# A change to a kernel

A Trainium2 kernel in Tile. Each change is traced through the code before it is run; then its result is given, and at the end why.

## The inputs

From the reference program:

~~~python
D_MODEL = 2048
BATCH = 1
SEQ = 256
DEPTH = 1
CHUNK = 64
CONV_W = 3
D_CONV = D_MODEL
N_HEADS = 16
N_KV_HEADS = 4
HEAD_DIM = 128
GROUP = N_HEADS // N_KV_HEADS
D_ATTN = N_HEADS * HEAD_DIM
D_KV = N_KV_HEADS * HEAD_DIM
IDX_HEADS = 16
IDX_DIM = 64
IDX_W_SCALE = (IDX_HEADS * IDX_DIM) ** -0.5
TOPK_MAX = 256
Q_BLOCK = 128
D_FF = 5632
ALPHA = (2.0 * DEPTH) ** 0.25
BETA = (8.0 * DEPTH) ** -0.25
LN_EPS = 1e-5
N_MOD = 6
_IN_SIZES = (D_CONV, D_CONV, D_CONV,
             D_ATTN, D_KV, D_KV,
             IDX_HEADS * IDX_DIM, IDX_DIM, IDX_HEADS,
             D_MODEL, D_MODEL)
D_IN = sum(_IN_SIZES)
kernel_name = "hybrid_shortconv_dsa_convffn_deepnorm_adaln"
_first_inputs = setup_inputs
_narrow_inputs = setup_inputs
~~~

The reference program's inputs, by name, type and shape:

~~~text
x: float32 [1, 256, 2048]
c: float32 [1, 2048]
w_cond: float32 [1, 2048, 12288]
b_cond: float32 [1, 12288]
w_in: float32 [1, 2048, 14416]
conv_a: float32 [1, 3, 2048]
idx_kn_g: float32 [1, 64]
idx_kn_b: float32 [1, 64]
w_a: float32 [1, 2048, 2048]
w_b: float32 [1, 2048, 2048]
w_o: float32 [1, 2048, 2048]
ln1_g: float32 [1, 2048]
ln1_b: float32 [1, 2048]
w_up: float32 [1, 2048, 11264]
conv_f: float32 [1, 3, 5632]
w_down: float32 [1, 5632, 2048]
ln2_g: float32 [1, 2048]
ln2_b: float32 [1, 2048]
~~~

## The kernel

This version passes the check below. Parts that the changes do not touch are left out, as marked.

~~~python
from contextlib import ExitStack
import numpy as np
import concourse.bass as bass
import concourse.tile as tile
from concourse import mybir
from concourse._compat import with_exitstack
from concourse.masks import make_identity
F32 = mybir.dt.float32
F32R = mybir.dt.float32r
AF = mybir.ActivationFunctionType
ALU = mybir.AluOpType
AX = mybir.AxisListType
P = 128
D = 2048
S = 256
KB = D // P
NT = S // P
G4 = 4
DFF = 5632
NFF = DFF // P
FF1 = 24
HEADS, KVH, HD = 16, 4, 128
IH, IDIM = 16, 64
TOPK = 64
CHUNK = 64
EPS = 1e-5
ALPHA = 2.0 ** 0.25
LOGIT_SCALE = HD ** -0.5
IDX_SCALE = (IH * IDIM) ** -0.5
NEG = -3.0e38
TAKEN = -3.3e38
OFF = -1.0e37
NSEG = 16
SEGS = ((0, 2, 4, 10, 512), (2, 4, 0, 10, 512), (0, 4, 10, 16, 512), (4, 8, 0, 16, 512),
        (8, 16, 0, 8, 256), (8, 12, 8, 16, 512), (12, 16, 8, 16, 512))
AHEAD = 3
LOADS = 4
SMALL_BLOCKS = 6
SMALL = 10
C_B, C_C, C_H, C_Q, C_K, C_V, C_QI, C_KI, C_GA, C_GB = (
    0, 2048, 4096, 6144, 8192, 8704, 9216, 10240, 10320, 12368)
class Step:
    def __init__(self, src, mm, after, width, cond, hold, by_hand):
        self.src, self.mm, self.after, self.width = src, mm, after, width
        self.cond, self.hold, self.by_hand = cond, hold, by_hand
        self.r = self.w = None
class Load:
    def __init__(self, src, width, use, small=False):
        self.src, self.width, self.use, self.small = src, width, use, small
@with_exitstack
def hybrid_block(ctx: ExitStack, tc: tile.TileContext, t, out):
    nc = tc.nc
    PSUM = bass.MemoryType.PSUM
    const = ctx.enter_context(tc.tile_pool(name="const", bufs=1))
    wts = ctx.enter_context(tc.tile_pool(name="wts", bufs=1))
    acts = ctx.enter_context(tc.tile_pool(name="acts", bufs=1))
    tmp = ctx.enter_context(tc.tile_pool(name="tmp", bufs=1))
    psum = ctx.enter_context(tc.tile_pool(name="psum", bufs=1, space=PSUM))
    stream = []
    def step(src, mm=None, after=None, width=D, cond=0.0, hold=None, by_hand=False):
        s = Step(src, mm, after, width, cond, hold, by_hand)
        stream.append(s)
        return s
    def do(f, *a):
        stream.append(lambda: f(*a))
    def mark():
        m = object()
        stream.append(m)
        return m
    def row(ap, n0, n):
        return bass.AP(tensor=ap.tensor, offset=ap.offset + n0, ap=[[0, P], [1, n]])
    def act(name, dt=F32):
        return acts.tile([P, G4, S], dt, tag="act", bufs=25, name=name)
    def rows_tile(name):
        return acts.tile([P, NT, 512], F32, tag="act", bufs=25, name=name)
    def t1k(name):
        return tmp.tile([P, S], F32, tag="t1k", bufs=5, name=name)
    def bank(name):
        return psum.tile([P, 512], F32, tag="mm", bufs=5, name=name)
    def abank(name):
        return psum.tile([P, 512], F32, tag="at", bufs=3, name=name)
    def raw(src, width=D):
        r = wts.tile([P, D], F32, tag="raw", bufs=LOADS, name="raw")
        nc.sync.dma_start(r[:, :width], src)
        return r
    def upper(s, r):
        n = s.width
        hi = wts.tile([P, D], F32R, tag="hi", bufs=4, name="hi")
        nc.scalar.copy(hi[:, :n], r[:, :n])
        s.r, s.w = r, (hi,)
    def lower(s):
        n, r, (hi,) = s.width, s.r, s.w
        lo = wts.tile([P, D], F32R, tag="lo", bufs=4, name="lo")
        nc.vector.tensor_sub(lo[:, :n], r[:, :n], hi[:, :n].bitcast(F32))
        s.w = hi, lo
    def split(hi, lo, x):
        nc.scalar.copy(hi, x)
        nc.vector.tensor_sub(lo, x, hi.bitcast(F32))
    class Split:
        def __init__(self, name):
            self.name, self.tiles = name, []
        def pair(self, b):
            if b // 2 == len(self.tiles):
                self.tiles.append(acts.tile([P, 2, 2, S], F32R, tag="act", bufs=25, name=f"{self.name}{b}"))
            return self.tiles[b // 2]
        def parts(self, b):
            x = self.pair(b)
            return x[:, b % 2, 0, :], x[:, b % 2, 1, :]
        def both(self, b):
            return self.pair(b)[:, b % 2].rearrange("p a b -> p (a b)")
    def wstat(ps, w, x, m=P):
        hi, lo = w
        for k in range(KB):
            wh, wl = hi[:, k * m:(k + 1) * m], lo[:, k * m:(k + 1) * m]
            nc.tensor.matmul(ps, wh, x.both(k), start=k == 0, stop=k == KB - 1, skip_group_check=True)
            nc.tensor.matmul(ps[:, :S], wl, x.parts(k)[0], start=False, stop=k == KB - 1, skip_group_check=True)
    def total(dst, ps):
        nc.scalar.copy(dst, ps[:, S:])
        yield 2
        nc.vector.tensor_add(dst, dst, ps[:, :S])
    def xstat(ps, w, x, b0, n, first=False, last=False):
        s = slice(n * P, (n + 1) * P)
        hi, lo = w
        for i in range(G4):
            xh, xl = x.parts(b0 + i)
            o = slice(i * 512, (i + 1) * 512)
            a, z = first and i == 0, last and i == G4 - 1
            nc.tensor.matmul(ps, xh[:, s], hi[:, o], start=a, stop=False, skip_group_check=True)
            nc.tensor.matmul(ps, xh[:, s], lo[:, o], start=False, stop=False, skip_group_check=True)
            nc.tensor.matmul(ps, xl[:, s], hi[:, o], start=False, stop=z, skip_group_check=True)
    def xstat_halves(pair, w, x, b0, n, first=False, last=False):
        s = slice(n * P, (n + 1) * P)
        hi, lo = w
        for c, ps in enumerate(pair):
# ... lines 135 to 142 left out
            if last:
                yield c
    def row_of(cols, dst, g0=0):
        for g, x in enumerate(dst, g0):
            ps = abank("row")
            for i in range(4):
                k = 4 * g + i
                nc.tensor.transpose(ps[:, i * P:(i + 1) * P], cols[:, k:k + 1].to_broadcast([P, P]), ident)
            nc.scalar.copy(x, ps)
    def flat(x):
        return x.rearrange("p a b -> p (a b)")
    ends_, sides = [], []
    def spawn(work, threads=sides):
        threads.append([work, 1])
    def beside(work, *a):
        do(lambda: spawn(work(*a)))
    def hop(phase):
        for threads in (ends_, sides):
            for th in list(threads):
                if th[1] == phase:
                    try:
                        th[1] = next(th[0])
                    except StopIteration:
                        threads.remove(th)
    def drain():
        while ends_ or sides:
            for phase in (1, 2, 3):
                hop(phase)
    const_mhalf = const.tile([P, 1], F32)
    c_col = const.tile([P, KB], F32)
    ident = const.tile([P, P], F32)
    c_b = tmp.tile([P, D], F32, tag="row", name="c_b")
    bcond = const.tile([P, 6, KB], F32)
    mod = const.tile([P, 6, KB], F32)
    half_sums = const.tile([P, 2, 2], F32)
    conv_a = const.tile([P, KB, 3], F32)
    conv_f = const.tile([P, NFF, 3], F32)
    ln1 = const.tile([P, 2, KB], F32)
    idx_gb = const.tile([P, 2, 2], F32)
    mhalf = const_mhalf
    def dot(p, k):
        def use(r):
            nc.vector.scalar_tensor_tensor(
                r, r, 1.0, c_b, op0=ALU.mult, op1=ALU.mult, accum_out=mod[:, p, k:k + 1])
            if p > 1 and k == KB - 1:
                nc.vector.tensor_add(mod[:, p], mod[:, p], bcond[:, p])
        return Load(t["w_cond"][p * KB + k], D, use)
    later = [(p, k) for p in (2, 3, 4, 5) for k in range(KB)]
    def conditioned(p):
        stream.append(p)
    def later_dot():
        return dot(*later.pop(0))
    u = Split("u")
    xt = {}
    def xload(g, a=0, b=G4):
        if g not in xt:
            xt[g] = act(f"xt{g}")
        nc.sync.dma_start(xt[g][:, a:b], t["x_t"][g][:, a:b])
    def modulate(k):
        g, i = divmod(k, G4)
        hi, lo = u.parts(k)
        shift, scale = mod[:, 0, k:k + 1], mod[:, 1, k:k + 1]
        x = xt[g][:, i, :]
        nc.scalar.activation(hi, x, AF.Identity, scale=scale, bias=shift)
        if k > 0:
            nc.scalar.activation(x, x, AF.Identity, scale=scale, bias=shift)
            nc.gpsimd.tensor_sub(lo, x, hi.bitcast(F32))
    def half_dot(p, k, h):
        def use(r):
            nc.vector.scalar_tensor_tensor(
                r, r, 1.0, c_b[:, h * 1024:(h + 1) * 1024], op0=ALU.mult, op1=ALU.mult,
                accum_out=half_sums[:, p, h:h + 1])
        return Load(t["w_cond"][p * KB + k][:, h * 1024:(h + 1) * 1024], 1024, use, True)
    def half_sum(k):
        nc.vector.tensor_add(half_sums[:, :, 0], half_sums[:, :, 0], bcond[:, :2, k])
        nc.vector.tensor_add(mod[:, :2, k], half_sums[:, :, 0], half_sums[:, :, 1])
    def modulated(k):
        g, i = divmod(k, G4)
        small = k < SMALL_BLOCKS
        items = [half_dot(p, k, h) for p in range(2) for h in range(2)] if small else [dot(0, k), dot(1, k)]
        if i == 2 and g < 3:
            items.insert(0, lambda: xload(g + 1))
        def make():
            yield 2
            modulate(k)
        def end():
            if small:
                half_sum(k)
            else:
                nc.vector.tensor_add(mod[:, :2, k], mod[:, :2, k], bcond[:, :2, k])
            spawn(make())
        return items + [end]
    qi, kT, q = [act(f"qi{g}") for g in range(2)], act("kT"), [act(f"q{g}") for g in range(4)]
    vt = rows_tile("v")
    cc, ch = [[rows_tile(f"{x}{g}") for g in range(4)] for x in ("cc", "ch")]
    dst = qi + [kT, vt] + q + [x for pair in zip(cc, ch) for x in pair]
    assert len(dst) == NSEG
    by_token = [3, *range(8, NSEG)]
    def seg_blocks(ps, w, k, i, n, c, first, last):
        hi, lo = w
        xh, xl = u.parts(k)
        a = slice(i * n + c * P, i * n + (c + 1) * P)
        nc.tensor.matmul(ps, hi[:, a], xh, start=first, stop=False, skip_group_check=True)
        nc.tensor.matmul(ps, hi[:, a], xl, start=False, stop=False, skip_group_check=True)
        nc.tensor.matmul(ps, lo[:, a], xh, start=False, stop=last, skip_group_check=True)
    def seg_tokens(ps, w, k0, k1, n, first=True, last=True):
        hi, lo = w
        for m in range(NT):
            s = slice(m * P, (m + 1) * P)
            for k in range(k0, k1):
                xh, xl = u.parts(k)
                a = slice((k - k0) * n, (k - k0 + 1) * n)
                nc.tensor.matmul(ps[m], xh[:, s], hi[:, a], start=first and k == k0, stop=False)
                nc.tensor.matmul(ps[m], xh[:, s], lo[:, a], start=False, stop=False)
                nc.tensor.matmul(ps[m], xl[:, s], hi[:, a], start=False, stop=last and k == k1 - 1)
    def seg_unit(sg, j, w, ps):
        k0, k1, u0, _, n = SEGS[sg]
        if u0 + j * n // 512 in by_token:
            f = [ps[0], ps[1]] if n == 512 else [ps[0][:, :256], ps[0][:, 256:]]
            seg_tokens(f, w, k0, k1, n)
            return
        for c in range(n // P):
            for k in range(k0, k1):
                seg_blocks(ps[c // 2][:, c % 2 * S:(c % 2 + 1) * S], w, k, k - k0, n, c, k == k0, k == k1 - 1)
    def seg_end(sg, j, ps):
        k0, _, u0, _, n = SEGS[sg]
        x = dst[u0 + j * n // 512]
        for h, p in enumerate(ps):
            if n == 256 and u0 + j * n // 512 in by_token:
                y, p = x[:, :, j % 2 * 256:(j % 2 + 1) * 256], p.rearrange("p (a b) -> p a b", a=2)
            else:
                b = h if n == 512 else j % 2
                y = flat(x)[:, b * 512:(b + 1) * 512]
            if k0 == 0:
                nc.scalar.copy(y, p)
            else:
                nc.vector.tensor_add(y, y, p)
    made = [2]
    def blocks(to):
        items = [x for k in range(made[0], to) for x in modulated(k)]
        made[0] = max(to, made[0])
        return items
    def segment(sg, to, each=None, cond=0.0, late=1):
        k0, k1, u0, u1, n = SEGS[sg]
        num = (u1 - u0) * 512 // n
        items, n0 = blocks(to), 0
        for j in range(num):
            ps = []
            def mm(w, j=j, ps=ps):
                ps += [bank("s") for _ in range(n // 256)]
                seg_unit(sg, j, w, ps)
            def after(j=j, ps=ps):
                seg_end(sg, j, ps)
                return
                yield
            step(t[f"w_s{sg}"][j], mm, after, (k1 - k0) * n, cond)
            n1 = len(items) * (j + 1) // (num - late)
            stream.extend(items[n0:n1])
            n0 = n1
            if each:
                each(j)
    lead_ps = []
    def lead_mm(k, w):
        hi, lo = w
        for j in range(4):
            if k == 0:
                lead_ps.append([(bank if 2 * j + i < 5 else abank)("lead") for i in range(2)])
            ps = lead_ps[j]
            a = slice(j * 512, (j + 1) * 512)
            if j in by_token:
                seg_tokens(ps, (hi[:, a], lo[:, a]), k, k + 1, 512, k == 0, k == 1)
                continue
            for c in range(4):
                seg_blocks(ps[c // 2][:, c % 2 * S:(c % 2 + 1) * S], w, k, j, 512, c,
                           k == 0 and c % 2 == 0, k == 1)
    def lead_split(r, w, j):
        a = slice(j * 512, (j + 1) * 512)
        nc.scalar.copy(w[0][:, a], r[:, a])
        nc.vector.tensor_sub(w[1][:, a], r[:, a], w[0][:, a].bitcast(F32))
    def first():
        nc.sync.dma_start(c_col, t["c"])
        nc.scalar.activation(c_col, c_col, AF.Silu)
        make_identity(nc, ident)
        nc.vector.memset(mhalf, -0.5)
        nc.vector.memset(idx_gb, 0.0)
        cond = [flat(act("cond")) for _ in range(4)]
        for i in range(3):
            nc.sync.dma_start(cond[i], t["w_c0"][i // 2][:, i % 2 * 1024:(i % 2 + 1) * 1024])
        xload(0, 0, 1)
        nc.sync.dma_start(bcond, t["b_cond"])
        for h in range(2):
            nc.sync.dma_start(cond[3][:, h * 512:(h + 1) * 512], t["w_c0"][1][:, 1024 + h * 512:1536 + h * 512])
        r = wts.tile([P, D], F32, tag="raw", bufs=LOADS, name="raw")
        for j in range(4):
            nc.sync.dma_start(r[:, j * 512:(j + 1) * 512], t["w_l"][0][:, j * 512:(j + 1) * 512])
        xload(0, 1, G4)
        ps = abank("cond")
        for i in range(4):
            for k in range(8 * (i % 2), 8 * (i % 2) + 8):
                nc.tensor.matmul(ps[:, i // 2:i // 2 + 1], cond[i][:, k % 8 * P:(k % 8 + 1) * P], c_col[:, k:k + 1],
                                 start=k == 0, stop=k == KB - 1, skip_group_check=True)
            if i < 3:
                for g in ((0,), (1,), (2, 3))[i]:
                    row_of(c_col, [c_b[:, g * 512:(g + 1) * 512]], g)
        w = [[wts.tile([P, D], F32R, tag=x, bufs=4, name=x) for x in ("hi", "lo")] for _ in range(2)]
        nc.vector.tensor_scalar_add(bcond[:, 1:3], bcond[:, 1:3], 1.0)
        nc.vector.tensor_scalar_add(bcond[:, 4:], bcond[:, 4:], 1.0)
        nc.vector.tensor_add(mod[:, :2, 0], ps[:, :2], bcond[:, :2, 0])
        modulate(0)
        x, (xh, xl) = xt[0][:, 0, :], u.parts(0)
        xm = t1k("xm")
        nc.vector.tensor_scalar(xm, x, mod[:, 1, 0:1], mod[:, 0, 0:1], op0=ALU.mult, op1=ALU.add)
        lead_split(r, w[0], 0)
        nc.vector.tensor_sub(xl, xm, xh.bitcast(F32))
        leads.extend([r, w])
    leads = []
    def second():
        r, w = leads[:2]
        for j in range(1, 4):
            lead_split(r, w[0], j)
        lead_mm(0, w[0])
    def third(q):
        w = leads[1]
        modulate(1)
        for j in range(4):
            lead_split(q, w[1], j)
        lead_mm(1, w[1])
    def lead_ends():
        for j in range(4):
            for h in range(2):
                nc.scalar.copy(flat(dst[j])[:, h * 512:(h + 1) * 512], lead_ps[j][h])
    def constants():
        nc.sync.dma_start(conv_a, t["conv_a"])
        nc.sync.dma_start(conv_f, t["conv_f"])
        nc.sync.dma_start(ln1, t["ln1_cols"])
        for j in range(2):
            nc.sync.dma_start(idx_gb[64 * j:64 * j + 64, j, :], t["idx_gb"])
    do(first)
    do(second)
    stream.extend(half_dot(p, 1, h) for p in range(2) for h in range(2))
    do(half_sum, 1)
    stream.append(Load(t["w_l"][1], D, third))
    stream.extend(["split", "split"])
    stream.extend(blocks(3))
    do(lead_ends)
    segment(0, 4, late=2)
    segment(1, 5)
    do(constants)
    segment(2, 8)
    def conv3(dst, x, w):
        for j in (1, 2):
            nc.vector.scalar_tensor_tensor(
                dst[:, j:], x[:, :S - j], w[:, 2 - j:3 - j], dst[:, j:], op0=ALU.mult, op1=ALU.add)
    off = []
    def rstd(dst, var):
        nc.vector.tensor_scalar_add(dst, var, EPS)
        nc.gpsimd.tensor_tensor(dst, dst, mhalf, op=ALU.pow)
    def indexer():
        yield 3
        zz = tmp.tile([P, NT, 2, P], F32, tag="rl", bufs=3, name="zz")
        nc.vector.memset(zz, 0.0)
        kiT = tmp.tile([P, 2, S], F32, tag="kiT", name="kiT")
        wi = tmp.tile([P, NT, IH], F32, tag="wi", name="wi")
        ps = abank("kwT")
        for n in range(NT):
            nc.tensor.transpose(ps[:, n * 256:n * 256 + 80], kw[:80, n * P:(n + 1) * P], ident[:80, :80])
        yield 1
        mvs, rss = [], []
        for n in range(NT):
            pn = ps[:, n * 256:n * 256 + 80]
            nc.scalar.activation(wi[:, n, :], pn[:, 64:80], AF.Copy, scale=IDX_SCALE)
            st = tmp.tile([P, 6], F32, tag="st6", bufs=2, name="st")
            mv = tmp.tile([P, 2], F32, tag="mv", bufs=2, name="mv")
            rs = tmp.tile([P, 1], F32, tag="rs", bufs=2, name="rs")
# ... lines 417 to 442 left out
        for n in range(NT):
            nk = (n + 1) * P
            per = 512 // nk
            sc = tmp.tile([P, S], F32, tag="sc", bufs=2, name="sc")[:, :nk]
            for h0 in range(0, IH, 2 * per):
# ... lines 448 to 457 left out
                for ps in pd:
                    rls.append(tmp.tile([P, 512], F32, tag="rl", bufs=3, name="rl"))
# ... lines 460 to 471 left out
        for n in range(NT):
# ... lines 473 to 476 left out
            m8 = tmp.tile([P, 8], F32, tag="m8", bufs=2, name="m8")
# ... lines 478 to 485 left out
    def attend(g, n):
        nk = (n + 1) * P
        per = 512 // nk
        if n == 0:
            o.append(act(f"o{g}"))
        yield 3
        lg = flat(act("lg"))[:, :4 * nk].rearrange("p (a b) -> p a b", a=4)
        pl = []
        for h0 in range(0, 4, per):
            pl.append(abank("lg"))
            for i in range(per):
                nc.tensor.matmul(
                    pl[-1][:, i * nk:(i + 1) * nk], q[g][:, h0 + i, n * P:(n + 1) * P],
                    kT[:, g, :nk], start=True, stop=True)
        yield 1
        for ps, h0 in zip(pl, range(0, 4, per)):
            nc.vector.scalar_tensor_tensor(
                lg[:, h0:h0 + per, :], ps.rearrange("p (a b) -> p a b", a=per), LOGIT_SCALE,
                off[n][:, None, :].to_broadcast([P, per, nk]), op0=ALU.mult, op1=ALU.add)
        mx = tmp.tile([P, 4], F32, tag="mx", bufs=2, name="mx")
        nc.vector.tensor_reduce(mx, lg, axis=AX.X, op=ALU.max, negate=True)
        yield 2
        sm = tmp.tile([P, 4], F32, tag="sm", bufs=2, name="sm")
        for i in range(4):
            nc.scalar.activation(lg[:, i, :], lg[:, i, :], AF.Exp, bias=mx[:, i:i + 1],
                                 accum_out=sm[:, i:i + 1])
        yield 1
        nc.vector.reciprocal(sm, sm)
        for i in range(4):
            nc.vector.tensor_scalar_mul(lg[:, i, :], lg[:, i, :], sm[:, i:i + 1])
        yield 3
        pt = []
        for k in range(n + 1):
            pt.append(abank("pT"))
            for i in range(4):
                nc.tensor.transpose(pt[-1][:, i * P:(i + 1) * P], lg[:, i, k * P:(k + 1) * P], ident)
        yield 1
        pTs = []
        for ps in pt:
            pTs.append(tmp.tile([P, 512], F32, tag="rl", bufs=3, name="pT"))
            nc.scalar.copy(pTs[-1], ps)
        yield 3
        po = abank("o")
        for k, pT in enumerate(pTs):
            nc.tensor.matmul(po, vt[:, k, g * P:(g + 1) * P], pT, start=k == 0, stop=k == n)
        yield 1
        nc.scalar.copy(o[g][:, :, n * P:(n + 1) * P], po.rearrange("p (a b) -> p a b", a=4))
    def attention():
        while len(off) < NT:
            yield 1
        for g in range(KVH):
            for n in range(NT):
                spawn(attend(g, n))
                for _ in range(3):
                    yield 1
    segment(3, 16)
    kws = []
    def kw_mm(w):
        kws.append(bank("kw"))
        wstat(kws[0][:80], w, u, 80)
    kw = t1k("kw")
    step(t["w_ki"], kw_mm, lambda: total(kw[:80], kws[0][:80]), KB * 80)
    def meanwhile(j):
        if j == 0:
            beside(indexer)
            beside(attention)
        if j == 3:
            do(lambda: ends_.append([qi_there(), 1]))
    def qi_there():
        scored[0] = 1
        return
        yield
    segment(4, 16, meanwhile)
    cv = []
    def convolve(g):
        nc.vector.tensor_mul(flat(cc[g]), flat(cc[g]), flat(ch[g]))
        cv.append(act(f"cv{g}"))
        yield 1
        for h in range(2):
            yield 3
            pt = bank("pz")
            for i in range(2):
                for n in range(NT):
                    c = (2 * h + i) * P
                    nc.tensor.transpose(pt[:, i * S + n * P:i * S + (n + 1) * P], cc[g][:, n, c:c + P], ident)
            yield 1
            for i in range(2):
                nc.scalar.activation(cv[g][:, 2 * h + i, :], pt[:, i * S:(i + 1) * S], AF.Copy,
                                     scale=conv_a[:, 4 * g + 2 * h + i, 2:3])
            yield 2
            for i in range(2):
                conv3(cv[g][:, 2 * h + i, :], pt[:, i * S:(i + 1) * S], conv_a[:, 4 * g + 2 * h + i, :])
            yield 1
    for j in range(8, NSEG):
        ps = []
        for sg in (5, 6):
            k0, k1, u0, _, n = SEGS[sg]
            def mm(w, sg=sg, k0=k0, k1=k1, n=n, ps=ps):
                if sg == 5:
                    ps += [bank("s"), bank("s")]
                seg_tokens(ps, w, k0, k1, n, sg == 5, sg == 6)
            def after(j=j, ps=ps):
                for n in range(NT):
                    nc.vector.tensor_add(dst[j][:, n, :], dst[j][:, n, :], ps[n])
                if j % 2:
                    spawn(convolve((j - 8) // 2))
                return
                yield
            step(t[f"w_s{sg}"][j - u0], mm, after if sg == 6 else None)
    ya = Split("ya")
    for j in range(KB):
        ps = []
        def mm(w, ps=ps):
            ps.append(bank("cb"))
            wstat(ps[0], w, u)
        def after(j=j, ps=ps):
            y, b = cv[j // 4][:, j % 4, :], t1k("b")
            yield from total(b, ps[0])
            nc.vector.tensor_mul(y, y, b)
            yield 1
            hi, lo = ya.parts(j)
            nc.scalar.copy(hi, y)
            yield 2
            nc.vector.tensor_sub(lo, y, hi.bitcast(F32))
        step(t["w_in"][j], mm, after, cond=0.1)
    def columns(name, w, c, x, each):
        ps = []
        for g in range(4):
            def mm(w, g=g):
                if g == 0:
                    ps.extend([bank(name), bank(name)])
                for n in range(NT):
                    xstat(ps[n], w, x, g * G4, n, g == 0, g == 3)
            def after():
                for n in range(NT):
                    each(n, ps[n])
                return
                yield
            step(t[w][c * 4 + g], mm, after if g == 3 else None, cond=0.75)
    def gated(c, x, gate, w, m):
        sg = []
        def gate_row(n, ps):
            if n == 0:
                sg.append(rows_tile("sg"))
                m.append(rows_tile("ma"))
            nc.scalar.activation(sg[0][:, n, :], ps, AF.Sigmoid)
        columns("g", "w_g", gate * 4 + c, u, gate_row)
        def product(n, ps):
            nc.vector.tensor_mul(m[-1][:, n, :], ps, sg[0][:, n, :])
            if n == NT - 1 and gate:
                spawn(merged(c))
# ... lines 637 to 639 left out
    def split_o():
        for k in range(KB):
            split(*yb.parts(k), o[k // 4][:, k % 4, :])
            if k % 4 == 3:
                yield 2
# ... lines 645 to 670 left out
    ab = const.tile([P, 2, KB], F32)
    st = tmp.tile([P, NT, 8, 6], F32, tag="stats", bufs=1, name="st1")
    u2 = Split("u2")
    def gate_rows():
        gm.extend(flat(x)[:, h * 512:(h + 1) * 512] for x in (act("gm"), act("gm")) for h in range(2))
        row_of(mod[:, 2, :], gm)
    def residual(c):
        v.append(rows_tile(f"v{c}"))
        xrs.append(rows_tile(f"xr{c}"))
        nc.sync.dma_start(xrs[c], t["x"][:, :, c * 512:(c + 1) * 512])
    def gated_rows(c, n, p, a0=0, a1=512):
        a = slice(a0, a1)
        y = v[c][:, n, a]
        nc.vector.tensor_mul(y, gm[c][:, a], p[:, :a1 - a0])
        nc.vector.scalar_tensor_tensor(y, xrs[c][:, n, a], ALPHA, y, op0=ALU.mult, op1=ALU.add)
        for i in range(a0, a1, 256):
            nc.vector.bn_stats(st[:, n, (c * 512 + i) // 256, :], v[c][:, n, i:i + 256])
    def moments(st, n):
        mv = tmp.tile([P, 2], F32, tag="mv", bufs=2, name="mv")
        rs = tmp.tile([P, 1], F32, tag="rs", bufs=2, name="rs")
        nc.vector.bn_aggr(mv, st[:, n].rearrange("p a b -> p (a b)"))
        rstd(rs, mv[:, 1:2])
        return mv[:, 0:1], rs
    def offset(mean, rs):
        off = tmp.tile([P, 1], F32, tag="nmr", bufs=2, name="nmr")
        nc.vector.scalar_tensor_tensor(off, mean, -1.0, rs, op0=ALU.mult, op1=ALU.mult)
        return off
    def rows_after(f, c, pm, *a):
        for n in range(NT):
            f(c, n, pm[n], *a)
            yield 2
    do(gate_rows)
    for c in range(4):
        do(residual, c)
        pm = []
        for g in range(4 if c < 3 else 1):
            def mm(w, c=c, g=g, pm=pm):
                if g == 0:
                    pm += [bank("m0"), bank("m1")] + [bank("m2")] * (c == 3)
                xstat(pm[0], w, mg, g * G4, 0, g == 0, g == 3)
                if c < 3:
                    xstat(pm[1], w, mg, g * G4, 1, g == 0, g == 3)
                else:
                    list(xstat_halves(pm[1:], w, mg, g * G4, 1, g == 0))
# ... lines 715 to 717 left out
    def gains():
        nc.vector.tensor_mul(ab[:, 0, :], ln1[:, 0, :], mod[:, 4, :])
        nc.vector.tensor_mul(ab[:, 1, :], ln1[:, 1, :], mod[:, 4, :])
        nc.vector.tensor_add(ab[:, 1, :], ab[:, 1, :], mod[:, 3, :])
# ... lines 722 to 724 left out
    def normed(n, rs, off, on_act):
        for g in range(KB // G4):
            y = v[g][:, n, :]
            if g in on_act:
                nc.scalar.activation(y, y, AF.Identity, scale=rs, bias=off)
            else:
                nc.vector.tensor_scalar(y, y, rs, off, op0=ALU.mult, op1=ALU.add)
    def turned_rows(n, g, ps):
        for i in range(G4):
            nc.tensor.transpose(ps[:, i * P:(i + 1) * P], v[g][:, n, i * P:(i + 1) * P], ident)
    def modulated2(n, g, ps):
        x = tmp.tile([P, G4, P], F32, tag="rl", bufs=3, name="u2")
# ... lines 737 to 746 left out
    def parts2(n, g, x, h, eng):
        lower2(n, g, x, h, upper2(n, g, x, h), eng)
    def upper2(n, g, x, h):
        w = u2.pair(g * G4 + 2 * h)
        hi = w[:, :, 0, n * P:(n + 1) * P]
        nc.scalar.copy(hi, x[:, 2 * h:2 * h + 2, :])
        return hi
    def lower2(n, g, x, h, hi, eng):
        lo = u2.pair(g * G4 + 2 * h)[:, :, 1, n * P:(n + 1) * P]
        eng.tensor_sub(lo, x[:, 2 * h:2 * h + 2, :], hi.bitcast(F32))
    firsts = [Step(t["w_up"][f], None, None, D, 0.0, None, True) for f in (0, NFF, 1)]
    fp = []
    def up_hi(j, k, n):
        hi = firsts[j].w[0]
        y = fp[j].rearrange("p (a b) -> p a b", a=2)[:, :, n * P:(n + 1) * P]
        nc.tensor.matmul(y, hi[:, k * P:(k + 1) * P], u2.pair(k)[:, k % 2, :, n * P:(n + 1) * P],
                         start=k == 0 and n == 0, stop=False, skip_group_check=True)
    def up_lo(j, k):
        lo = firsts[j].w[1]
        nc.tensor.matmul(fp[j][:, :S], lo[:, k * P:(k + 1) * P], u2.parts(k)[0], start=False, stop=k == KB - 1,
                         skip_group_check=True)
    saved = {}
    def first_norm():
        ws = [s.w for s in ends]
        for i, w in enumerate(ws):
            xstat(po[0], w, mg, (i + 1) * G4, 0, False, i == 2)
        gated_rows(3, 0, po[0])
        mean, rs = moments(st, 0)
        off0 = offset(mean, rs)
        normed(0, rs, off0, ())
        for i in (0, 1):
            list(xstat_halves(po[1:], ws[i], mg, (i + 1) * G4, 1))
# ... lines 779 to 794 left out
        last = hi
# ... lines 796 to 835 left out
        stream.append(Load(s_.src, D, lambda r, s_=s_: upper(s_, r)))
# ... lines 837 to 840 left out
    def ln_load(c):
        gr = lnr[c] = rows_tile("lnrow")
        nc.sync.dma_start(gr[:, 0, :], row(t["ln1_g"], c * 512, 512))
        nc.sync.dma_start(gr[:, 1, :], row(t["ln1_b"], c * 512, 512))
    def ln_apply(c):
        gr = lnr[c]
        for n in range(NT):
            nc.gpsimd.tensor_mul(v[c][:, n, :], v[c][:, n, :], gr[:, 0, :])
            nc.gpsimd.tensor_add(v[c][:, n, :], v[c][:, n, :], gr[:, 1, :])
    st2 = tmp.tile([P, NT, 8, 6], F32, tag="stats2", bufs=1, name="st2")
    gf, ln2 = [], []
    def output(n):
        mean, rs = moments(st2, n)
        for c in range(4):
            y = v[c][:, n, :]
            nc.vector.scalar_tensor_tensor(y, y, mean, ln2[c][:, 0, :], op0=ALU.subtract, op1=ALU.mult)
        for c in range(4):
            y = v[c][:, n, :]
            nc.vector.scalar_tensor_tensor(y, y, rs, ln2[c][:, 1, :], op0=ALU.mult, op1=ALU.add)
            nc.sync.dma_start(out[n * P:(n + 1) * P, c * 512:(c + 1) * 512], y)
    def channel(h, f, f0, hold):
        pa, pg, y = [], [], []
        def mm_a(w):
            pa.append(bank("ha"))
            wstat(pa[0], w, u2)
# ... lines 866 to 875 left out
        def mm_g(w):
            pg.append(bank("hg"))
            wstat(pg[0], w, u2)
# ... lines 879 to 900 left out
    def down_rows(c, n, p, half, a0=0, a1=512):
        a = slice(a0, a1)
        x = v[c][:, n, a]
        y = tmp.tile([P, 512], F32, tag="rl", bufs=3, name="yd")[:, :a1 - a0]
# ... lines 905 to 911 left out
    def second_gate():
        row_ = tmp.tile([P, D], F32, tag="row", name="gf")
        gf.extend(row_[:, g * 512:(g + 1) * 512] for g in range(4))
        row_of(mod[:, 5, :], gf)
    def ln2_load(c):
        ln2.append(rows_tile("ln2"))
        nc.sync.dma_start(ln2[c][:, 0, :], row(t["ln2_g"], c * 512, 512))
        nc.sync.dma_start(ln2[c][:, 1, :], row(t["ln2_b"], c * 512, 512))
    for half, (f0, f1) in enumerate(((0, FF1), (FF1, NFF))):
# ... lines 921 to 934 left out
        for c in range(4):
            pm = []
            final = half == 1 and c == 3
            for g in range(ng - 3 if final else ng):
                def mm(w, g=g, pm=pm, h=h, ng=ng, final=final):
                    if g == 0:
                        pm += [bank("y0"), bank("y1")] + [bank("y2")] * final
                    xstat(pm[0], w, h, g * G4, 0, g == 0, g == ng - 1)
                    if final:
                        list(xstat_halves(pm[1:], w, h, g * G4, 1, g == 0))
                    else:
                        xstat(pm[1], w, h, g * G4, 1, g == 0, g == ng - 1)
                step(t["w_down"][c * (NFF // G4) + f0 // G4 + g], mm,
                     (lambda c=c, pm=pm, half=half: rows_after(down_rows, c, pm, half)) if g == ng - 1 else None)
            if final:
                last = [step(t["w_down"][c * (NFF // G4) + f0 // G4 + g]) for g in range(ng - 3, ng)]
                def finish(pm=pm, h=h, ng=ng):
                    for i, s in enumerate(last):
                        xstat(pm[0], s.w, h, (ng - 3 + i) * G4, 0, False, i == 2)
                    down_rows(3, 0, pm[0], 1)
                    output(0)
                    for i, s in enumerate(last):
                        for c in xstat_halves(pm[1:], s.w, h, (ng - 3 + i) * G4, 1, False, i == 2):
                            down_rows(3, 1, pm[1 + c], 1, c * 256, c * 256 + 256)
                    output(1)
                do(finish)
    steps = [s for s in stream if isinstance(s, Step)]
    order, passed, at, credit = [], set(), 0, 0.0
    split_to = {upper: 0, lower: 0}
    def split_next(part, to):
        while split_to[part] < min(to, len(steps)):
            x = steps[split_to[part]]
            if x.hold and x.hold not in passed:
                return
            if not x.by_hand:
                order.append(Load(x.src, x.width, lambda r, x=x: upper(x, r), x.width <= 1024) if part is upper
                             else lambda x=x: lower(x))
            split_to[part] += 1
    for s in stream:
        if isinstance(s, int):
            while later and later[0][0] <= s:
                order.append(later_dot())
        elif s == "split":
            split_next(upper, split_to[upper] + 1)
            split_next(lower, split_to[upper])
        elif not isinstance(s, Step):
            if isinstance(s, Load) or callable(s):
                order.append(s)
            else:
                passed.add(s)
        else:
            at += 1
            order.append(lambda: hop(1))
            split_next(upper, at + AHEAD)
            split_next(lower, min(at + AHEAD - 1, split_to[upper]))
            if later:
                credit += s.cond
                if credit >= 1.0:
                    credit -= 1.0
                    order.append(later_dot())
            if s.mm:
                order.append(lambda s=s: s.mm(s.w))
            order.append(lambda: hop(2))
            order.append(lambda: hop(3))
            if s.after:
                order.append(lambda s=s: spawn(s.after(), ends_))
    loads = [x for x in order if isinstance(x, Load)]
    begun, used, held = [], 0, {False: 0, True: 0}
    def small(src, width):
        r = flat(act("raw"))
        nc.sync.dma_start(r[:, :width], src)
        return r
    with tc.manual_schedule():
        for x in order:
            if not isinstance(x, Load):
                x()
                continue
            while len(begun) < len(loads):
                y = loads[len(begun)]
                if held[y.small] >= (SMALL if y.small else LOADS - 1 + (used > 0)):
                    break
                held[y.small] += 1
                begun.append(small(y.src, y.width) if y.small else raw(y.src, y.width))
            held[x.small] -= 1
            used += 1
            x.use(begun[used - 1])
def _columns(w):
    k, n = w.shape
    return np.ascontiguousarray(w.reshape(k // P, P, n // P, P).transpose(2, 1, 0, 3)).reshape(n // P, P, k)
def _rows(w):
    k, n = w.shape
    w = w.reshape(k // 512, 4, P, n // 512, 512).transpose(3, 0, 2, 1, 4)
    return np.ascontiguousarray(w).reshape(n // 512 * (k // 512), P, 2048)
def _segment(w, k0, k1, u0, u1, n):
    w = w[k0 * P:k1 * P, u0 * 512:u1 * 512].reshape(k1 - k0, P, -1, n).transpose(2, 1, 0, 3)
    return np.ascontiguousarray(w).reshape(w.shape[0], P, (k1 - k0) * n)
def _layout(a):
    x, w_in = a["x"][0], a["w_in"][0]
    both = np.stack([w_in[:, C_C:C_H].reshape(D, 4, 512), w_in[:, C_H:C_Q].reshape(D, 4, 512)], 2)
    seg = np.concatenate([w_in[:, a:b] for a, b in (
        (C_QI, C_KI), (C_K, C_V), (C_V, C_QI), (C_Q, C_K))] + [both.reshape(D, 2 * D)], 1)
    return {
        "x": x.reshape(NT, P, D).transpose(1, 0, 2),
        "x_t": x.T.reshape(KB // G4, G4, P, S).transpose(0, 2, 1, 3),
        "c": a["c"].reshape(KB, P).T,
        "w_cond": a["w_cond"][0].T.reshape(6 * KB, P, D),
        "b_cond": a["b_cond"][0].reshape(6, KB, P).transpose(2, 0, 1),
        "w_c0": np.stack([a["w_cond"][0][:, p * D:p * D + P].reshape(KB, P, P).transpose(1, 0, 2).reshape(P, D)
                          for p in range(2)]),
        "w_l": seg[:2 * P, :D].reshape(2, P, D),
        "w_in": _columns(w_in[:, :C_C]),
        "w_g": _rows(w_in[:, C_GA:]),
        "w_ki": w_in[:, C_KI:C_KI + 80].reshape(KB, P, 80).transpose(1, 0, 2).reshape(P, KB * 80),
        **{f"w_s{i}": _segment(seg, *g) for i, g in enumerate(SEGS)},
        "conv_a": a["conv_a"][0].reshape(3, KB, P).transpose(2, 1, 0),
        "idx_gb": np.stack([a["idx_kn_g"][0], a["idx_kn_b"][0]], 1),
        "w_a": _rows(a["w_a"][0]),
        "w_b": _rows(a["w_b"][0]),
        "w_o": _rows(a["w_o"][0]),
        "ln1_cols": np.stack([a["ln1_g"][0], a["ln1_b"][0]]).reshape(2, KB, P).transpose(2, 0, 1),
        "ln1_g": a["ln1_g"][0],
        "ln1_b": a["ln1_b"][0],
        "w_up": _columns(a["w_up"][0]),
        "conv_f": a["conv_f"][0].reshape(3, NFF, P).transpose(2, 1, 0),
        "w_down": _rows(a["w_down"][0]),
        "ln2_g": a["ln2_g"][0],
        "ln2_b": a["ln2_b"][0],
    }
def build(shapes):
    import concourse.bacc as bacc
    nc = bacc.Bacc("TRN2", target_bir_lowering=False, num_devices=1, dynamic_dma_scratch_size=512)
    t = {n: nc.dram_tensor(f"in_{n}", list(s), F32, kind="ExternalInput").ap() for n, s in shapes.items()}
    out = nc.dram_tensor("out", [S, D], F32, kind="ExternalOutput").ap()
    with tile.TileContext(nc, schedule_with_timeline_sim=True) as tc:
        hybrid_block(tc, t, out)
    return nc
def kernel(**inputs):
    from concourse.bass_utils import run_bass_kernel_spmd
    arrays = {n: np.ascontiguousarray(v) for n, v in _layout({k: np.asarray(v) for k, v in inputs.items()}).items()}
    nc = build({n: v.shape for n, v in arrays.items()})
    r = run_bass_kernel_spmd(nc, [{f"in_{n}": v for n, v in arrays.items()}], core_ids=[0])
    return r.results[0]["out"].reshape(1, S, D)
~~~

## The check

Each version is built for the chip and then run in the instruction-level simulator with its race detector on. The run must end, and the outputs must be finite and agree with the reference within bounds. A version can fail by a data race, a semaphore race, a deadlock, NaN or inf, wrong values, a read of memory that it has not written, or a refusal by the build. The simulator fills memory that was never written with NaN and refuses most reads of bytes that still belong to an earlier tile. Tile gives a tile its slot at its first write; tiles of one tag take their slots in the order in which the code first writes them, while other ready work may be reordered; a deadlock over slots is found when the kernel is built.

## Change 1, to the kernel above

~~~diff
--- before.py
+++ after.py
@@ -31,11 +31,13 @@
 TAKEN = -3.3e38
 OFF = -1.0e37
 NSEG = 16
-SEGS = ((0, 2, 4, 10, 512), (2, 4, 0, 10, 512), (0, 4, 10, 16, 512), (4, 8, 0, 16, 512),
-        (8, 16, 0, 8, 256), (8, 12, 8, 16, 512), (12, 16, 8, 16, 512))
+SEGS = ((0, 2, 4, 10, 512), (0, 4, 10, 16, 512), (2, 4, 0, 10, 512), (4, 8, 0, 10, 512),
+        (4, 8, 10, 16, 512), (8, 12, 10, 16, 512), (8, 16, 0, 8, 256), (8, 12, 8, 10, 512),
+        (12, 16, 8, 16, 512))
 AHEAD = 3
 LOADS = 4
 SMALL_BLOCKS = 6
+WARM = (14, 12, 16)
 SMALL = 10
 C_B, C_C, C_H, C_Q, C_K, C_V, C_QI, C_KI, C_GA, C_GB = (
     0, 2048, 4096, 6144, 8192, 8704, 9216, 10240, 10320, 12368)
@@ -175,6 +177,7 @@
     bcond = const.tile([P, 6, KB], F32)
     mod = const.tile([P, 6, KB], F32)
     half_sums = const.tile([P, 2, 2], F32)
+    lead_sums = const.tile([P, 8], F32)
     conv_a = const.tile([P, KB, 3], F32)
     conv_f = const.tile([P, NFF, 3], F32)
     ln1 = const.tile([P, 2, KB], F32)
@@ -255,25 +258,25 @@
                 nc.tensor.matmul(ps[m], xh[:, s], hi[:, a], start=first and k == k0, stop=False)
                 nc.tensor.matmul(ps[m], xh[:, s], lo[:, a], start=False, stop=False)
                 nc.tensor.matmul(ps[m], xl[:, s], hi[:, a], start=False, stop=last and k == k1 - 1)
-    def seg_unit(sg, j, w, ps):
-        k0, k1, u0, _, n = SEGS[sg]
-        if u0 + j * n // 512 in by_token:
+    def seg_unit(sg, u, half, w, ps, first, last):
+        k0, k1, _, _, n = SEGS[sg]
+        if u in by_token:
             f = [ps[0], ps[1]] if n == 512 else [ps[0][:, :256], ps[0][:, 256:]]
-            seg_tokens(f, w, k0, k1, n)
+            seg_tokens(f, w, k0, k1, n, first, last)
             return
         for c in range(n // P):
             for k in range(k0, k1):
-                seg_blocks(ps[c // 2][:, c % 2 * S:(c % 2 + 1) * S], w, k, k - k0, n, c, k == k0, k == k1 - 1)
-    def seg_end(sg, j, ps):
-        k0, _, u0, _, n = SEGS[sg]
-        x = dst[u0 + j * n // 512]
+                seg_blocks(ps[c // 2][:, c % 2 * S:(c % 2 + 1) * S], w, k, k - k0, n, c,
+                           first and k == k0 and c % 2 == 0, last and k == k1 - 1)
+    def seg_end(u, half, ps, keep):
+        x = dst[u]
         for h, p in enumerate(ps):
-            if n == 256 and u0 + j * n // 512 in by_token:
-                y, p = x[:, :, j % 2 * 256:(j % 2 + 1) * 256], p.rearrange("p (a b) -> p a b", a=2)
+            if half is not None and u in by_token:
+                y, p = x[:, :, half * 256:(half + 1) * 256], p.rearrange("p (a b) -> p a b", a=2)
             else:
-                b = h if n == 512 else j % 2
+                b = h if half is None else half
                 y = flat(x)[:, b * 512:(b + 1) * 512]
-            if k0 == 0:
+            if keep:
                 nc.scalar.copy(y, p)
             else:
                 nc.vector.tensor_add(y, y, p)
@@ -282,25 +285,32 @@
         items = [x for k in range(made[0], to) for x in modulated(k)]
         made[0] = max(to, made[0])
         return items
-    def segment(sg, to, each=None, cond=0.0, late=1):
-        k0, k1, u0, u1, n = SEGS[sg]
-        num = (u1 - u0) * 512 // n
-        items, n0 = blocks(to), 0
-        for j in range(num):
+    def segments(sgs, u0, u1, to=0, late=1, each=None, then=None):
+        n = SEGS[sgs[0]][4]
+        units = [(u, h) for u in range(u0, u1) for h in ((None,) if n == 512 else (0, 1))]
+        items, n0, at = blocks(to), 0, 0
+        for i, (u, half) in enumerate(units):
             ps = []
-            def mm(w, j=j, ps=ps):
-                ps += [bank("s") for _ in range(n // 256)]
-                seg_unit(sg, j, w, ps)
-            def after(j=j, ps=ps):
-                seg_end(sg, j, ps)
-                return
-                yield
-            step(t[f"w_s{sg}"][j], mm, after, (k1 - k0) * n, cond)
-            n1 = len(items) * (j + 1) // (num - late)
-            stream.extend(items[n0:n1])
-            n0 = n1
+            for sg in sgs:
+                k0, k1, ua, _, _ = SEGS[sg]
+                def mm(w, sg=sg, u=u, half=half, ps=ps):
+                    if sg == sgs[0]:
+                        ps += [bank("s") for _ in range(n // 256)]
+                    seg_unit(sg, u, half, w, ps, sg == sgs[0], sg == sgs[-1])
+                def after(u=u, half=half, ps=ps):
+                    seg_end(u, half, ps, SEGS[sgs[0]][0] == 0)
+                    if then:
+                        then(u)
+                    return
+                    yield
+                j = u - ua if half is None else 2 * (u - ua) + half
+                step(t[f"w_s{sg}"][j], mm, after if sg == sgs[-1] else None, (k1 - k0) * n)
+                at += 1
+                n1 = len(items) * at // (len(units) * len(sgs) - late)
+                stream.extend(items[n0:n1])
+                n0 = n1
             if each:
-                each(j)
+                each(i)
     lead_ps = []
     def lead_mm(k, w):
         hi, lo = w
@@ -325,39 +335,50 @@
         make_identity(nc, ident)
         nc.vector.memset(mhalf, -0.5)
         nc.vector.memset(idx_gb, 0.0)
-        cond = [flat(act("cond")) for _ in range(4)]
-        for i in range(3):
-            nc.sync.dma_start(cond[i], t["w_c0"][i // 2][:, i % 2 * 1024:(i % 2 + 1) * 1024])
+        cond = [[flat(act("cond")) for _ in range(2)] for _ in range(2)]
+        pieces = [(0, 0, 0, 1024), (1, 0, 0, 1024), (0, 1, 0, 1024), (1, 1, 0, 512), (1, 1, 512, 1024)]
+        for p, h, a, b in pieces:
+            nc.sync.dma_start(cond[p][h][:, a:b], t["w_cond"][p * KB][:, h * 1024 + a:h * 1024 + b])
+        r = wts.tile([P, D], F32, tag="raw", bufs=LOADS, name="raw")
+        nc.sync.dma_start(r[:, :512], t["w_l"][0][:, :512])
         xload(0, 0, 1)
         nc.sync.dma_start(bcond, t["b_cond"])
-        for h in range(2):
-            nc.sync.dma_start(cond[3][:, h * 512:(h + 1) * 512], t["w_c0"][1][:, 1024 + h * 512:1536 + h * 512])
-        r = wts.tile([P, D], F32, tag="raw", bufs=LOADS, name="raw")
-        for j in range(4):
+        for j in range(1, 4):
             nc.sync.dma_start(r[:, j * 512:(j + 1) * 512], t["w_l"][0][:, j * 512:(j + 1) * 512])
         xload(0, 1, G4)
-        ps = abank("cond")
-        for i in range(4):
-            for k in range(8 * (i % 2), 8 * (i % 2) + 8):
-                nc.tensor.matmul(ps[:, i // 2:i // 2 + 1], cond[i][:, k % 8 * P:(k % 8 + 1) * P], c_col[:, k:k + 1],
-                                 start=k == 0, stop=k == KB - 1, skip_group_check=True)
-            if i < 3:
-                for g in ((0,), (1,), (2, 3))[i]:
-                    row_of(c_col, [c_b[:, g * 512:(g + 1) * 512]], g)
+        warm = bank("warm")
+        for g in range(4):
+            ps = (bank if g == 3 else abank)("row")
+            for i in range(4):
+                nc.tensor.transpose(ps[:, i * P:(i + 1) * P],
+                                    c_col[:, 4 * g + i:4 * g + i + 1].to_broadcast([P, P]), ident)
+            (nc.vector.tensor_copy if g % 2 else nc.scalar.copy)(c_b[:, g * 512:(g + 1) * 512], ps)
+        for i, x in enumerate((None, cond[0][1], cond[1][1])):
+            for _ in range(WARM[i]):
+                nc.tensor.transpose(warm[:, :P], ident if x is None else x[:, -P:], ident)
+        for i, (p, h, a, b) in enumerate(pieces):
+            x = cond[p][h][:, a:b]
+            nc.vector.scalar_tensor_tensor(
+                x, x, 1.0, c_b[:, h * 1024 + a:h * 1024 + b], op0=ALU.mult, op1=ALU.mult,
+                accum_out=lead_sums[:, i:i + 1])
         w = [[wts.tile([P, D], F32R, tag=x, bufs=4, name=x) for x in ("hi", "lo")] for _ in range(2)]
-        nc.vector.tensor_scalar_add(bcond[:, 1:3], bcond[:, 1:3], 1.0)
-        nc.vector.tensor_scalar_add(bcond[:, 4:], bcond[:, 4:], 1.0)
-        nc.vector.tensor_add(mod[:, :2, 0], ps[:, :2], bcond[:, :2, 0])
+        nc.vector.tensor_add(mod[:, :2, 0], lead_sums[:, :2], lead_sums[:, 2:4])
+        nc.vector.tensor_add(mod[:, 1:2, 0], mod[:, 1:2, 0], lead_sums[:, 4:5])
+        nc.vector.tensor_add(mod[:, :2, 0], mod[:, :2, 0], bcond[:, :2, 0])
+        nc.vector.tensor_scalar_add(mod[:, 1:2, 0], mod[:, 1:2, 0], 1.0)
+        nc.scalar.copy(w[0][0][:, :512], r[:, :512])
         modulate(0)
         x, (xh, xl) = xt[0][:, 0, :], u.parts(0)
         xm = t1k("xm")
         nc.vector.tensor_scalar(xm, x, mod[:, 1, 0:1], mod[:, 0, 0:1], op0=ALU.mult, op1=ALU.add)
-        lead_split(r, w[0], 0)
+        nc.vector.tensor_sub(w[0][1][:, :512], r[:, :512], w[0][0][:, :512].bitcast(F32))
         nc.vector.tensor_sub(xl, xm, xh.bitcast(F32))
         leads.extend([r, w])
     leads = []
     def second():
         r, w = leads[:2]
+        nc.vector.tensor_scalar_add(bcond[:, 1:3], bcond[:, 1:3], 1.0)
+        nc.vector.tensor_scalar_add(bcond[:, 4:], bcond[:, 4:], 1.0)
         for j in range(1, 4):
             lead_split(r, w[0], j)
         lead_mm(0, w[0])
@@ -385,10 +406,10 @@
     stream.extend(["split", "split"])
     stream.extend(blocks(3))
     do(lead_ends)
-    segment(0, 4, late=2)
-    segment(1, 5)
+    segments((0,), 4, 10, 4, 2)
     do(constants)
-    segment(2, 8)
+    segments((1,), 10, 16, 8)
+    segments((2, 3), 0, 10, 12)
     def conv3(dst, x, w):
         for j in (1, 2):
             nc.vector.scalar_tensor_tensor(
@@ -538,7 +559,7 @@
                 spawn(attend(g, n))
                 for _ in range(3):
                     yield 1
-    segment(3, 16)
+    segments((4, 5), 10, 16, 16, 3)
     kws = []
     def kw_mm(w):
         kws.append(bank("kw"))
@@ -555,7 +576,7 @@
         scored[0] = 1
         return
         yield
-    segment(4, 16, meanwhile)
+    segments((6,), 0, 8, each=meanwhile)
     cv = []
     def convolve(g):
         nc.vector.tensor_mul(flat(cc[g]), flat(cc[g]), flat(ch[g]))
@@ -576,22 +597,11 @@
             for i in range(2):
                 conv3(cv[g][:, 2 * h + i, :], pt[:, i * S:(i + 1) * S], conv_a[:, 4 * g + 2 * h + i, :])
             yield 1
-    for j in range(8, NSEG):
-        ps = []
-        for sg in (5, 6):
-            k0, k1, u0, _, n = SEGS[sg]
-            def mm(w, sg=sg, k0=k0, k1=k1, n=n, ps=ps):
-                if sg == 5:
-                    ps += [bank("s"), bank("s")]
-                seg_tokens(ps, w, k0, k1, n, sg == 5, sg == 6)
-            def after(j=j, ps=ps):
-                for n in range(NT):
-                    nc.vector.tensor_add(dst[j][:, n, :], dst[j][:, n, :], ps[n])
-                if j % 2:
-                    spawn(convolve((j - 8) // 2))
-                return
-                yield
-            step(t[f"w_s{sg}"][j - u0], mm, after if sg == 6 else None)
+    def pair_done(u):
+        if u % 2:
+            spawn(convolve((u - 8) // 2))
+    segments((7, 8), 8, 10, then=pair_done)
+    segments((8,), 10, 16, then=pair_done)
     ya = Split("ya")
     for j in range(KB):
         ps = []
@@ -999,7 +1009,7 @@
             if s.after:
                 order.append(lambda s=s: spawn(s.after(), ends_))
     loads = [x for x in order if isinstance(x, Load)]
-    begun, used, held = [], 0, {False: 0, True: 0}
+    begun, used, held = {}, 0, {False: 0, True: 0}
     def small(src, width):
         r = flat(act("raw"))
         nc.sync.dma_start(r[:, :width], src)
@@ -1009,15 +1019,14 @@
             if not isinstance(x, Load):
                 x()
                 continue
-            while len(begun) < len(loads):
-                y = loads[len(begun)]
-                if held[y.small] >= (SMALL if y.small else LOADS - 1 + (used > 0)):
-                    break
-                held[y.small] += 1
-                begun.append(small(y.src, y.width) if y.small else raw(y.src, y.width))
+            for i in range(used, min(used + 12, len(loads))):
+                y = loads[i]
+                if i not in begun and held[y.small] < (SMALL if y.small else LOADS - 1 + (used > 0)):
+                    held[y.small] += 1
+                    begun[i] = small(y.src, y.width) if y.small else raw(y.src, y.width)
             held[x.small] -= 1
             used += 1
-            x.use(begun[used - 1])
+            x.use(begun.pop(used - 1))
 def _columns(w):
     k, n = w.shape
     return np.ascontiguousarray(w.reshape(k // P, P, n // P, P).transpose(2, 1, 0, 3)).reshape(n // P, P, k)
@@ -1039,8 +1048,6 @@
         "c": a["c"].reshape(KB, P).T,
         "w_cond": a["w_cond"][0].T.reshape(6 * KB, P, D),
         "b_cond": a["b_cond"][0].reshape(6, KB, P).transpose(2, 0, 1),
-        "w_c0": np.stack([a["w_cond"][0][:, p * D:p * D + P].reshape(KB, P, P).transpose(1, 0, 2).reshape(P, D)
-                          for p in range(2)]),
         "w_l": seg[:2 * P, :D].reshape(2, P, D),
         "w_in": _columns(w_in[:, :C_C]),
         "w_g": _rows(w_in[:, C_GA:]),
~~~

### Trace

1. The diff, in order:
 - `SEGS` gets nine entries and `WARM` is new. Weights `w_s0..w_s8` follow.
 - `lead_sums` is a new const [P, 8].
 - `seg_unit` and `seg_end` take `u`, `half`, `first`, `last`, `keep`. They touch the "mm" banks and `dst`.
 - `segments` replaces `segment` and may run several segs into one bank set.
 - `first()` computes block 0 of `mod` on VectorE from `w_cond`, with `warm` and `row` banks and four "act" cond tiles.
 - The `bcond` increments move to `second()`.
 - The calls become (0), (1), (2,3), (4,5), (6), (7,8), (8).
 - The load loop looks 12 loads ahead and skips a kind that is full. It touches tags "raw" (4), "act" (25) and the sync queue.
 - `w_c0` is dropped.

2. Coverage of blocks.
 - Units 0-3 get lead 0-2, then 2-4, 4-8, 8-16.
 - Units 4-7 get 0-2, 2-4, 4-8, 8-16.
 - Units 8-9 get 0-2, 2-4, 4-8, 8-12, 12-16.
 - Units 10-15 get 0-4, 4-8, 8-12, 12-16.
 Each block is counted once. `keep` is true only for segs 0 and 1, the first writers of units 4-9 and 10-15; `lead_ends` writes 0-3. Index `j = u - ua` stays inside each array: seg 8 with u=15 gives 7 of 8, and seg 6 with u=7, half=1 gives 15 of 16.

3. Accumulation flags. A bank now holds two column groups over two segs. `first and k == k0 and c % 2 == 0` clears the bank once, and the c=1 group overwrites where its bits are clear. The Trainium skill's PSUM page names this idiom for groups on disjoint columns. In `seg_tokens` with n=256 both halves share one bank, each with a first matmul. The second clears bits only after the first half is finished within that call, and data survive. The only n=256 call has one seg, so nothing accumulates later. This holds.

4. `first()`. `w_cond[p*KB]` holds output rows p*D+0..127, and `c_b` is c along the row, so the products sum correctly. Pieces 0,1 go to `lead_sums[:, :2]`, 2,3 to `[:, 2:4]`, and piece 4 is added for p=1. Scale gains 1.0 once through `mod[:, 1:2, 0]`, because `bcond` is raised later, in `second()`, before `half_sum(1)`. The warm transposes of the cond tiles read loaded columns (896:1024) and precede the in-place products, so write-after-read order is kept by Tile. Banks: `row`, `warm`, then five leads in five slots, each earlier one already finished. No fault.

5. Does `begun.pop(used - 1)` always find its load? If x is not begun, no later load of its kind is begun, as the scan goes upward; so `held` of that kind is 0 and x is begun. Yes.

6. Do the small loads fit in 25 "act" slots? They are `act("raw")`, width <= 1024. Seg 2 (1024 wide) now runs after units 10-15 exist. Steps are numbered by `at`, and the upper of step index `at+2` is issued at step `at`. Seg 0 takes at 1-6, seg 1 at 7-12, segs (2,3) at 13-32. Even indices st12..st30 are small, odd ones raw.

7. Items of (2,3): blocks 8..11 give 3+3+4+3 = 13, placed by `13*i//19`. Local step 5 gives 3, so `end` of block 8 falls after at=17. `make()` yields 2 at hop(1) of at=18, and `modulate(8)` runs in hop(2) of at=18. It writes `hi`, the first write of u pair 4, on ScalarE.

8. Live "act" tiles before it: `dst` 16 (u15 was written at hop(1) of at=13), u pairs 0-3, `xt[2]` for blocks 8-11. `xt[1]` ended with `modulate(7)` at at=12. Sum: 21, leaving 4.

9. Small loads begun by then. At at=18 the load st20 is met, and the window is the next 12 loads from it:
 - 0 st20 small, 1 dot
 - 2 st21, 3 st22 small, 4 dot
 - 5 st23, 6 st24 small
 - 7 st25, 8 st26 small, 9 dot
 - 10 st27, 11 st28 small
 `range(used, used + 12)` includes offset 11. So st20, st22, st24, st26 and st28 are all begun in code order before `modulate(8)`. `SMALL` = 10 does not hold any back. 21 + 5 = 26, and pair 4 makes 27.

10. Who frees slots? Small tile st20 is freed by `lower(st20)`, a VectorE op issued at at=19. It needs only the upper of st20, which is ahead on ScalarE, so it runs. That slot goes to st28, the earlier first write in the code. Now 21 + {22, 24, 26, 28} = 25, full, and pair 4 still waits. The next release is st22: `upper(st22)` is a ScalarE copy at at=20 and its lower follows at at=21. That copy sits behind `modulate(8)` on ScalarE, which waits for the slot. `xt[2]` is needed through block 11, `dst` and u far longer.

11. Could an earlier point free one more? st18's lower is issued at at=17 and its slot goes to st26, begun at the load after st17. st16's slot goes to st24 likewise. Both are already counted. Could ScalarE take `upper(st22)` first? The trace is inside `tc.manual_schedule()`, which reads as keeping written order; ScalarE itself is strict FIFO per the Trainium skill's PSUM page. The cycle is pair 4 -> st22 release -> `upper(st22)` -> `modulate(8)`.

12. Earlier tight points. At at=12, pair 3 makes 16+5+5: dst 15, pairs 4, xt 2, smalls st14, st16, st18, st20, st22 = 26. It needs one release, `lower(st14)` at at=13 on VectorE, independent of the waiting ScalarE op. It closes. u15 then gets the slot that `xt[1]` leaves after `modulate(7)`. So the first block is pair 4.

13. The old order ran its 1024-wide seg for units 0-9 before units 10-15 were written, so six fewer `dst` tiles were live; this count does not contradict the passing version.

14. Remaining places. Blocks 12-15 finish by local step 10 of (4,5), before seg 6 needs them. `pair_done` spawns `convolve` for u = 9, 11, 13, 15 after their last sums. The left-out parts (indexer, merged, channel and others) do not enter the cycle.

15. Weighing: values and flags look right. The slot cycle in steps 9-11 is met at build and follows from the written order. It is over by exactly one slot, so it rests on the count and on `manual_schedule` keeping ScalarE's order. The forecast is a deadlock over "act" slots.

Verdict before the run: it deadlocks (chance of passing: 27 in 100).

### Result

The version deadlocked.

~~~text
DeadlockException: Deadlock detected!
Tile u8_1137 (needed by I-1138, InstActivation from kernel.py::209) is waiting for a slot of tag 'act' of pool 'acts' (bufs=25); all of that tag's slots are held by cc0_90, cc1_91, cc2_92, cc3_93, ch0_94, ch1_95, ch2_96, ch3_97, kT_84, q0_85, q1_86, q2_87, q3_88, qi0_82, qi1_83, raw_1083, raw_827, raw_952, raw_991, u0_211, u2_438, u4_723, u6_859, v_89, xt2_771.
Tile raw_1164 (needed by I-1165, InstDMACopy from kernel.py::86) is waiting for a slot of tag 'raw' (without tag= or offset=, a tile's tag is its name) of pool 'wts' (bufs=4); all of that tag's slots are held by raw_1081, raw_1144, raw_989, raw_994.
If the tiles on a line above must be live at the same time, raise bufs= for their tag or give some of them another tag.
  line 1081, in kernel: nc = build({n: v.shape for n, v in arrays.items()})
  line 1075, in build: with tile.TileContext(nc, schedule_with_timeline_sim=True) as tc:
~~~

## Trying a fix

Steps 9 to 11 found this: u8_1137 is pair 4, and raw_1083, raw_827, raw_952 and raw_991 fill the "act" slots beside sixteen dst tiles, u0 to u6 and xt2. Small weight loads must leave "act" once seg 0 is over; SMALL alone cannot spare the half dots.

~~~diff
--- before.py
+++ after.py
@@ -978,5 +978,6 @@
                 return
             if not x.by_hand:
-                order.append(Load(x.src, x.width, lambda r, x=x: upper(x, r), x.width <= 1024) if part is upper
+                order.append(Load(x.src, x.width, lambda r, x=x: upper(x, r),
+                                  x.width <= 1024 and split_to[part] < SEGS[0][3] - SEGS[0][2]) if part is upper
                              else lambda x=x: lower(x))
             split_to[part] += 1
~~~

Only the six seg 0 weights and the half dots stay small, so blocks 8 to 11 peak at 16 dst, six pairs and two xt tiles, 24, and pair 7 makes 25 with xt3. Seg 2 weights join the four "raw" slots, freed in order. The remaining risk is later: six fewer steps before ya push attention into it, with left-out lines in the count. Chance of passing: 77 in 100.

The patched version passed the check.

The run confirms that moving the seg 2 weights to tag "raw" lets "act" serve every first write. The patch cures the slot cycle and adds no ordering beyond the four "raw" slots. It gives up the look-ahead that seg 2 had in "act". The forecast's "six fewer steps before ya" holds only for the steps after the spawn of `indexer`, 25 against 31; all steps before ya number 71 in both. The patched version was not run on a chip.

## Why change 1 failed

The deciding rule, from the check's text on slots and the message: a tile of a full tag waits, and the release it needs must not lie behind that wait. The same width test stood in the kernel before the change, but there the 1024-wide seg over units 0-9 ran before units 10-15 existed, so six fewer `dst` tiles were live when its weights were staged.

On a chip. The build stops while the instructions are being ordered, so no program exists and nothing reaches a chip.

The trace in hindsight. The forecast was right. Steps 8 to 11 decided it, and their counts hold. Recounted, `13*5//19` = 3 puts block 8's `end` after at=17, and offset 11 of the window is st28.

Step 12 writes "16+5+5" for 15 + 4 + 2 + 5; its total of 26 is right.

Step 11 rested on a reading of `manual_schedule`, "which reads as keeping written order". The result fits that reading: the tile left waiting belongs to an activation. Step 12's claim that pair 3 closes is confirmed, since `u6` holds a slot. The cycle needed no left-out line, and the patched version passed with only the choice of tag for the seg 2 weights altered.

To carry over. When segments are reordered or the load look-ahead changes, and staging tiles share a tag with long-lived results, count that tag's live tiles at each first write. Check that the next release does not depend on work that sits behind the waiting instruction, on its own engine as here or through other engines and queues.
